# A change to a kernel

A Trainium2 kernel in raw Bass. Each change is traced through the code before it is run; then its result is given, and at the end why.

## The inputs

From the reference program:

~~~python
D_MODEL = 1024
BATCH = 1
SEQ = 256
DEPTH = 2
MEM_LEN = 256
EPS = 1e-6
D_FF = 2816
CONV_WIDTH = 3
CONV_CH = D_MODEL // 2
SWA_HEADS = 8
SWA_KV_HEADS = 2
SWA_HEAD_DIM = 64
WINDOW = 128
MOBA_HEADS = 8
MOBA_KV_HEADS = 4
MOBA_HEAD_DIM = D_MODEL // MOBA_HEADS
MOBA_BLOCK = 256
MOBA_TOPK = 3
MOBA_Q_CHUNK = 16
REL_BUCKETS = 32
REL_MAX_DIST = 128
REL_HEADS = SWA_HEADS
XA_HEADS = 4
XA_HEAD_DIM = 128
XA_W = XA_HEADS * XA_HEAD_DIM
N_EVEN = (DEPTH + 1) // 2
N_ODD = DEPTH // 2
SWA_Q_W = SWA_HEADS * SWA_HEAD_DIM
SWA_KV_W = SWA_KV_HEADS * SWA_HEAD_DIM
EVEN_IN = 3 * CONV_CH + SWA_Q_W + 2 * SWA_KV_W
EVEN_MIX = CONV_CH + SWA_Q_W
MOBA_Q_W = MOBA_HEADS * MOBA_HEAD_DIM
MOBA_KV_W = MOBA_KV_HEADS * MOBA_HEAD_DIM
ODD_IN = MOBA_Q_W + 2 * MOBA_KV_W
DEPTH_2 = 1
CHUNK = 64
D_PLE = 256
D_CONV = 512
CONV_WIDTH_2 = 31
N_HEADS_GLA = 4
D_GLA_K = 256
D_GLA_V = 512
HEAD_K = D_GLA_K // N_HEADS_GLA
HEAD_V = D_GLA_V // N_HEADS_GLA
GATE_RANK = 16
GATE_TAU = 16.0
def setup_inputs(seed=0):
    out = dict(first_inputs(seed))
    for name, value in second_inputs(seed + 1).items():
        if name != "x":
            out[name + "_2"] = value
    return out
def setup_inputs(seed=0):
    import zlib
    import numpy as np
    out = dict(_drawn_inputs(seed))
    spreads = {}
    factors = {'ffn1_norm': 3.516,
     'ev_sinks': 4.247,
     'xa_norm': 8.0,
     'mem_norm': 8.0,
     'ffn2_norm': 5.214,
     'conv_b_2': 3.878,
     'conv_ln_g_2': 3.096,
     'conv_ln_b_2': 8.0,
     'gate_b_2': 3.905,
     'gla_norm_2': 3.432,
     'ffn2_norm_2': 3.567,
     'ple_norm_2': 7.155}
    for name, (base, spread) in spreads.items():
        noise = np.random.default_rng([zlib.crc32(name.encode()), seed]).standard_normal(out[name].shape)
        drawn = base * np.exp(spread * noise) if base else spread * noise
        out[name] = __import__('jax').numpy.asarray(drawn.astype(out[name].dtype))
    for name, factor in factors.items():
        out[name] = (out[name] * factor).astype(out[name].dtype)
    return out
~~~

## The kernel

This version passes the check below. Parts that the changes do not touch are left out, as marked.

~~~python
from contextlib import ExitStack
import numpy as np
import concourse.bass as bass
from concourse import mybir
P = 128
T = 256
NT = T // P
D = 1024
KD = D // P
FF = 2816
UC = 256
NJ = FF // UC
# ... lines 13 to 20 left out
NAT_BEFORE_2 = 7 + 4 + 2 + 4
# ... lines 22 to 29 left out
ROWS, COLS, PAIRED, RANK, WIDE = "rows", "cols", "paired", "rank", "wide"
GATE_RANK = 16
CONV_TAPS = 31
CONV_GROUP = 32
CONV_STRIPS = P // CONV_GROUP
CONV_STEPS = 8
CONV_BANK = (0, 1, 2, 3)
GLU_WIDTH = 288
STRIP = 256 + CONV_STEPS - 1
SCORE_BANKS = ((6, 7), (0, 3))
OUT_BANKS = (6, 7)
F32 = mybir.dt.float32
F32R = mybir.dt.float32r
U32 = mybir.dt.uint32
ALU = mybir.AluOpType
ACT = mybir.ActivationFunctionType
AX = mybir.AxisListType
VECTORS, COL_OF, _at = [], {}, 0
for _input, _name, _n in (("ffn1_norm", "ffn1", 16), ("mem_norm", "mem", 8), ("mix_norm", "mix", 16),
# ... lines 49 to 55 stand in the diff
COL_OF["first_taps"] = _at
N_COLS = _at + 31
FIRST_COLS = 24
FIRST_ROWS = 16
def bucket_starts():
    d = np.arange(256)
    nf = np.maximum(d, 1).astype(np.float32)
    large = 16 + (np.log(nf / np.float32(16)) / np.float32(np.log(8.0)) * np.float32(16)).astype(np.int32)
    b = np.where(d < 16, d, np.minimum(large, 31))
# ... lines 65 to 72 left out
    def next(self, name, n=1):
        self.seen[name] += n
        self.eng.wait_ge(self.sems[name], self.seen[name])
    def skip(self, name, n):
        self.seen[name] += n
def build(nc, a, out):
# ... lines 79 to 153 left out
    with ExitStack() as ctx:
        def sb(name, shape, dt=F32):
            return ctx.enter_context(nc.sbuf_tensor(name, shape, dt))
        raw = sb("raw", [P, RAW, 2 * HALF])
        w_hi = sb("w_hi", [P, SPL, HALF], F32R)
        w_lo = sb("w_lo", [P, SPL, HALF], F32R)
        x = sb("x", [P, NT, D])
        xT = sb("xT", [P, KD, 2, T], F32R)
        xT_hi, xT_lo = xT[:, :, 0, :], xT[:, :, 1, :]
        yT_hi = sb("yT_hi", [P, KD, T], F32R)
        yT_lo = sb("yT_lo", [P, KD, T], F32R)
        memT_hi = sb("memT_hi", [P, KD, T], F32R)
        memT_lo = sb("memT_lo", [P, KD, T], F32R)
        hid_hi = sb("hid_hi", [P, 4, T], F32R)
        hid_lo = sb("hid_lo", [P, 4, T], F32R)
# ... lines 169 to 175 stand in the diff
        diag = sb("diag", [P, NT, P])
        scale_row = sb("scale_row", [P, T])
        small = sb("small", [P, 256])
        rank_w = sb("rank_w", [P, T])
        rank_x = sb("rank_x", [P, T])
        table = sb("table", [8, 32])
        spread = sb("spread", [8, 384])
        bank = ctx.enter_context(nc.psum_tensor("bank", [P, 8, 512], F32))
# ... lines 184 to 197 left out
        mem_in = arena[:, 8192:10240].rearrange("p (t d) -> p t d", t=NT)
        junk = arena[:, 0:1024]
        result = arena[:, 0:2048].rearrange("p (t d) -> p t d", t=NT)
# ... lines 201 to 208 left out
        v_sb = arena[:, 9216:10240].rearrange("p (t d) -> p t d", t=NT)
        mem_k = arena[:, 10240:11264].rearrange("p (h t) -> p h t", t=T)
        mem_v = arena[:, 11264:12288].rearrange("p (t d) -> p t d", t=NT)
        col_rows = arena[:, 2176:2560].rearrange("p (a c) -> p a c", a=3)
        swa_vT = arena[:, 8960:9216]
        swa_k, swa_v = k_sb[:, 0, :], arena[:, 9216:9472].rearrange("p (t d) -> p t d", t=NT)
# ... lines 215 to 219 left out
        PAD = CONV_TAPS - 1
# ... lines 221 to 225 left out
        g_v = arena[:, 4224:5248].rearrange("p (t d) -> p t d", t=NT)
        g_r = arena[:, 5248:6272].rearrange("p (t d) -> p t d", t=NT)
        g_z, g_l, g_cum = arena[:, 6272:6784], arena[:, 6784:7296], arena[:, 7296:7808]
        e_pos, e_neg, e_end = arena[:, 7808:8320], arena[:, 8320:8832], arena[:, 8832:9344]
        q_dec, q_neg = g_z, g_l
        k_neg, k_pos, k_end = arena[:, 9344:9856], arena[:, 9856:10368], arena[:, 10368:10880]
        k_nat = bias[:, 6:8, :].rearrange("p a c -> p (a c)")
        score = arena[:, 10880:11904].rearrange("p (h c) -> p h c", h=2)
        ones = arena[:, 11904:12032]
        ln_rstd = e_end[:, 0:T]
# ... lines 236 to 242 stand in the diff
        squares = arena[:, 7168:9216].rearrange("p (t d) -> p t d", t=NT)
        ple_gate = arena[:, 9216:11264].rearrange("p (t d) -> p t d", t=NT)
        groups_of_pair = 2 * CONV_STRIPS
        strips = [arena[:, at:at + groups_of_pair * STRIP].rearrange("p (g c) -> p g c", c=STRIP) for at in (7268, 2120)]
        def tap_weights(tile):
            m = (memT_lo if tile >= 2 else memT_hi)[:, :, :].rearrange("p k t -> p (k t)").bitcast(F32)
            return m[:, (tile % 2) * HALF:(tile % 2 + 1) * HALF].rearrange("p (j c) -> p j c", c=CONV_GROUP)
        spread_dram = nc.dram_tensor("spread_dram", [8, 384], F32).ap()
# ... lines 251 to 257 stand in the diff
            residual mean_sq mem_rstd_ready mem_normed diag_ready scale_psum scale_ready scaled xT_psum xT_hi_ready xT_lo_ready acc_ready
            gate_part_ready up_part_ready gate_summed up_summed gate_scaled up_scaled act_gate_ready hidden_ready hidden_hi_ready hidden_lo_ready
            q_ready proj_sb nat_sb vT_ready v_psum scores first_rows max_ready exp_ready probs_ready probT_psum probT_even probT_odd
            out_psum y_hi_ready y_lo_ready conv_v_ready conv_ready conv_tap dve_step act_step
            rank_psum decays gla_operands gla_scores score_ready kv_psum states_ready ln_ready
            k_nat_psum k_nat_ready glu_ready glu_stored first_strips_loaded second_strips_loaded conv_psum conv_evac o_square gated mean_psum var_in var_psum gate_ready gate_added with_gain first_guess pool_root ple_rstd_ready final_sq_ready final_rstd_ready act_result dve_result""".split()
        sem = {n: ctx.enter_context(nc.semaphore(n)) for n in names}
        raw_ready = [ctx.enter_context(nc.semaphore(f"raw_ready{i}")) for i in range(RAW)]
        block = ctx.enter_context(nc.Block())
        def d_bank(t, n):
# ... lines 268 to 294 left out
        def _(sp):
            def load(u, src, i=None):
# ... lines 297 to 314 left out
                if u == 0:
# ... lines 316 to 318 left out
                    for n in range(4):
                        part = slice(n * UC, (n + 1) * UC)
# ... lines 321 to 331 left out
            while u < len(units):
                if done < len(ffns) and u == ffns[done][0]:
# ... lines 334 to 340 left out
                    if u == 0:
                        sp.dma_start(mem_in[:, :, :], a["mem"][0].rearrange("(t p) d -> p t d", p=P))\
                            .then_inc(sem["mem_loaded"], 16)
                        sp.dma_start(sink, a["ev_sinks"].to_broadcast([P, 8])).then_inc(sem["sinks_loaded"], 16)
                        sp.dma_start(gain_row[:, :], a["final_norm"].rearrange("(a n) -> a n", a=1).to_broadcast([P, D]))\
# ... lines 346 to 364 left out
            for n in range(2):
                sp.wait_ge(sem["act_result"], n + 1)
                part = slice(n * 512, (n + 1) * 512)
                sp.dma_start(out_rows[:, 0, part], result[:, 0, part]).then_inc(sem["out_stored"], 16)
            sp.wait_ge(sem["dve_result"], 1)
            sp.dma_start(out_rows[:, 1, 512:D], result[:, 1, 512:D]).then_inc(sem["out_stored"], 16)
            sp.wait_ge(sem["out_stored"], 16 * 4)
        @block.gpsimd
        def _(pool):
# ... lines 374 to 381 left out
            with nc.allow_non_contiguous_dma(reason="1024 values by channel"):
                pool.dma_start(cols[:, FIRST_ROWS:FIRST_COLS], a["mem_norm"].rearrange("(k p) -> p k", p=P))\
# ... lines 384 to 386 left out
            for b in range(32):
                lo, hi = 256 - starts[b + 1], 256 - starts[b]
                last = pool.tensor_copy(spread[:, lo:hi], table[:, b:b + 1].to_broadcast([8, hi - lo]))
                last.then_inc(sem["spread_ready"], 1)
            pool.wait_ge(sem["spread_ready"], 32)
            pool.dma_start(spread_dram, spread[:, :]).then_inc(sem["spread_stored"], 16)
            pool.memset(col_rows[P - CONV_GROUP:P, 1, :], 0.0).then_inc(sem["rows_zero"], 1)
            for name, n, at in VECTORS[2:]:
                if name != "conv_w_2":
                    pool.dma_start(col_rows[at % P:at % P + n, at // P, :], rows_of_vector(a[name]))\
# ... lines 397 to 401 left out
            for r in range(CONV_STRIPS):
                taps = a["conv_w_2"][0, r * CONV_STEPS:min((r + 1) * CONV_STEPS, CONV_TAPS), :]
                n = taps.shape[0] * (4 * P // CONV_GROUP)
                pool.dma_start(col_rows[0:n, 1, r * CONV_GROUP:(r + 1) * CONV_GROUP],
                               taps.rearrange("j (s c) -> (j s) c", c=CONV_GROUP)).then_inc(sem["vectors_loaded"], 16)
            pool.wait_ge(sem["spread_stored"], 16)
            pool.dma_start(bass.AP(shift_dram.tensor, 0, [[8 * 512 + 1, P], [512, 8], [1, 384]]),
                           bass.AP(spread_dram.tensor, 0, [[0, P], [384, 8], [1, 384]])).then_inc(sem["spread_shifted"], 16)
            pool.wait_ge(sem["spread_shifted"], 16)
            by_distance = shift_dram[:, :, P - 1:P - 1 + T]
            pool.dma_start(bias[:, :, :], by_distance).then_inc(sem["bias_loaded"], 16)
            pool.wait_ge(sem["bias_loaded"], 16)
# ... lines 414 to 416 left out
            for n, m in enumerate((conv_c[:, 0, :], conv_u, conv_c[:, 1, :], conv_u, conv_b[:, 0, :], conv_b[:, 1, :])):
                pool.wait_ge(sem["nat_sb"], (1, 2, 4, 5, 6, 7)[n])
# ... lines 419 to 422 left out
            pool.dma_start(bias[:, :, :], by_distance).then_inc(sem["bias_loaded"], 16)
# ... lines 424 to 444 left out
            for half, m in enumerate((memT_hi, memT_lo)):
                m = m[:, :, :].rearrange("p k t -> p (k t)").bitcast(F32)
                for tile in range(1 - half, 2):
                    with pool.Fori(0, CONV_STEPS) as j:
                        for n in range(CONV_STRIPS):
                            tap = cols[:, bass.ds(16 * j + (w + 4 * (2 * half + tile) + n), 1)]
                            pool.tensor_tensor(m[:, bass.ds(j * (4 * g) + (tile * HALF + n * g), g)], one_of_group[:, :],
                                               tap.to_broadcast([P, g]), ALU.mult).then_inc(sem["tap_diags"], 1)
            pool.wait_ge(sem["scale_ready"], 8)
            for n in range(2):
                pool.wait_ge(sem["nat_sb"], NAT_BEFORE_2 + 1 + 2 * n)
# ... lines 456 to 479 left out
        def _(act):
            c = Counter(act, sem)
            v_next = [0]
            def split(i=None, v=None):
                v = v_next[0] if v is None else v
                if v >= n_half:
                    return
                slot = (v // 2) % RAW
                if v % 2 == 0:
                    need = landed[v // 2]
                    act.wait_ge(raw_ready[slot], need if i is None else need + 16 * LOOP_HALVES // 2 // RAW * i)
                if v >= SPL:
                    need = v - SPL + 1
                    act.wait_ge(sem["half_done"], need if i is None else need + LOOP_HALVES * i)
                src, hi, _ = raw_half(v)
                act.activation(hi, src, ACT.Copy).then_inc(sem["hi_ready"], 1)
                if i is None:
                    v_next[0] += 1
            def splits(n):
                for _ in range(n):
                    split()
# ... lines 501 to 528 left out
            def ffn_step(f, j, i=None, after_sums=None, after_hidden=None, after_low=None):
# ... lines 530 to 534 left out
                def gate_low():
                    act.wait_ge(sem["half_done"], plus(g_half + 2, LOOP_HALVES))
                    act.activation(gate_part[:, :, :], bank[:, 0:2, T:2 * T], ACT.Copy).then_inc(sem["gate_part_ready"], 1)
                def up_low():
                    act.wait_ge(sem["half_done"], plus(g_half + 4, LOOP_HALVES))
                    act.activation(up_part[:, :, :], bank[:, 2:4, T:2 * T], ACT.Copy).then_inc(sem["up_part_ready"], 1)
# ... lines 541 to 564 left out
                act.activation(hid_hi[:, 2 * jb:2 * jb + 2, :], hidden[:, jb, :].rearrange("p (s t) -> p s t", s=2),
                               ACT.Copy).then_inc(sem["hidden_hi_ready"], 1)
# ... lines 567 to 610 left out
            def evac(n, dst, b, func=ACT.Copy, src=None):
                act.wait_ge(sem["half_done"], n)
                src = bank[:, b, :] if src is None else src
                act.activation(dst, src, func).then_inc(sem["nat_sb"], 1)
            def evac_nat(n, dst, b, func=ACT.Copy):
# ... lines 616 to 618 left out
                last.then_inc(sem["nat_sb"], 1)
            def evac_rows(n, dst, b, scaled=True):
                for t in range(NT):
# ... lines 622 to 625 left out
                    act.activation(dst[:, t, :], bank[:, b + t, :], ACT.Copy, scale=rstd[:, t:t + 1] if scaled else 1.0)\
                        .then_inc(sem["nat_sb"], 1)
            def halves(m):
                return m.rearrange("p (s t) -> p s t", s=2)
            def evac_q(n, b):
                act.wait_ge(sem["half_done"], n)
                act.activation(q_sb[:, 2 * b:2 * b + 2, :], halves(bank[:, b, :]), ACT.Copy).then_inc(sem["q_ready"], 1)
            def softmax_exp(groups, sinks, from_psum=False):
                for g, (t, heads, nk) in enumerate(groups):
                    c.next("max_ready")
                    for n in range(len(heads)):
# ... lines 637 to 639 left out
                        last = act.activation(dst, src, ACT.Exp, bias=neg_max[:, m:m + 1],
                                              scale=q_scale[:, t:t + 1] if from_psum else 1.0,
# ... lines 642 to 647 left out
            def probT_copies(groups, which):
                for g in range(len(groups)):
                    c.next("probT_psum")
                    if g % 2 == which:
                        act.activation(probT[:, g, :], bank[:, PROBT_BANK[g], :], ACT.Copy)\
                            .then_inc(sem["probT_even"], 1)
            def y_hi(n_banks, dst):
                for n in range(n_banks):
                    c.next("out_psum")
                    d, s = dst(n)
                    act.activation(d, s, ACT.Copy).then_inc(sem["y_hi_ready"], 1)
# ... lines 659 to 661 left out
            for n in range(4):
                xT_his(COL_OF["ffn1"], xT_hi, ks=range(2 * n, 2 * n + 2))
# ... lines 664 to 668 left out
                last = act.activation(hi, src, ACT.Copy)
# ... lines 670 to 675 left out
            act.activation(hi, src, ACT.Copy).then_inc(sem["second_hi_ready"], 1)
            act.wait_ge(raw_ready[1], landed[1])
            src, hi, _ = both_halves(1, 4, KD)
            act.activation(hi, src, ACT.Copy).then_inc(sem["hi_ready"], 2)
            v_next[0] = 4
            def first_squares():
                split()
                for n in range(4):
                    act.wait_ge(sem[f"x{n}_loaded"], 16)
                for t in range(NT):
                    mean_square(t)
            ffn(after_low=first_squares)
            norm(COL_OF["mix"])
# ... lines 689 to 699 left out
            act.activation(swa_vT, bank[:, 5, 0:T], ACT.Copy).then_inc(sem["vT_ready"], 1)
            splits(1)
            c.next("v_psum")
            for t in range(NT):
                last = act.activation(swa_v[:, t, :], bank[:, 7, t * P:(t + 1) * P], ACT.Copy,
                                      scale=rstd[:, t:t + 1])
            last.then_inc(sem["nat_sb"], 1)
# ... lines 707 to 720 left out
            y_hi(4, lambda n: (yT_hi[:, 4 + 2 * (n % 2):6 + 2 * (n % 2), (n // 2) * P:(n // 2 + 1) * P],
                               bank[:, swa_y_bank(n // 2, n % 2), 0:T].rearrange("p (i q) -> p i q", i=2)))
            splits(2)
            for n in range(2):
                act.wait_ge(sem["conv_ready"], n + 1)
                act.activation(yT_hi[:, 2 * n:2 * n + 2, :], halves(conv_y[:, n, :]), ACT.Copy).then_inc(sem["y_hi_ready"], 1)
            splits(6)
            def cross(l):
                norm(COL_OF["xa"] + KD * l)
# ... lines 730 to 734 left out
                if l == 0:
                    for n in range(2):
                        evac(v + 6 + 2 * n, mem_k[:, 2 * n:2 * n + 2, :], 4 + n, src=halves(bank[:, 4 + n, :]))
# ... lines 738 to 744 left out
                y_hi(2, lambda n: (yT_hi[:, 2 * n:2 * n + 2, :], halves(bank[:, XA_BANK + n, :])))
                splits(4)
            cross(0)
            norm(COL_OF["ffn2"])
            ffn()
            norm(COL_OF["ffn1"] + KD)
            ffn()
            norm(COL_OF["mix"] + KD)
# ... lines 753 to 766 left out
            evac(v + 18, mem_k[:, 0:2, :], 6, src=halves(bank[:, 6, :]))
            splits(2)
            evac(v + 20, mem_k[:, 2:4, :], 7, src=halves(bank[:, 7, :]))
            probT_copies(MOBA_GROUPS, 0)
            y_hi(4, lambda n: (yT_hi[:, 4 * (n // 2):4 * (n // 2) + 4, (n % 2) * P:(n % 2 + 1) * P],
                               bank[:, y_bank(n % 2, n // 2), :].rearrange("p (i q) -> p i q", i=4)))
            splits(8)
            cross(1)
            norm(COL_OF["ffn2"] + KD)
            ffn()
            def second_squares():
                for t in range(NT):
                    c.next("residual", 2)
# ... lines 780 to 786 stand in the diff
            v = v_next[0] - LEAD
            splits(5)
            c.next("decays")
            act.activation(g_l, g_l, ACT.Exp).then_inc(sem["act_step"], 1)
            c.next("act_step")
            act.activation(g_l, g_l, ACT.Ln, bias=1.0).then_inc(sem["act_step"], 1)
            c.next("act_step")
            splits(1)
            c.next("decays")
            act.activation(e_pos, g_cum, ACT.Exp, scale=1.0 / 16)
            act.activation(e_neg, g_cum, ACT.Exp, scale=-1.0 / 16).then_inc(sem["act_step"], 1)
            c.next("act_step")
            c.next("decays")
            act.activation(e_end, e_end, ACT.Exp, scale=1.0 / 16)
            act.activation(decay, decay_in, ACT.Exp, scale=1.0 / 16).then_inc(sem["act_step"], 1)
            c.next("act_step")
            def glu_store(pair):
                act.wait_ge(sem["glu_ready"], pair + 1)
                rows = glu_dram.rearrange("(n p) c -> p n c", p=P)
                tiles = slice(2 * pair + 1 - pair, 2 * pair + 2)
                act.dma_start(rows[:, tiles, :], glu[:, tiles, :])\
                    .then_inc(sem["glu_stored"], 16)
            def strip_loads(pair, name):
                act.wait_ge(sem["glu_stored"], 16 * (pair + 1))
                first = 0 if pair else CONV_STRIPS
                for r in range(CONV_STRIPS):
                    at = (pair * groups_of_pair + first) * CONV_GROUP * GLU_WIDTH + r * CONV_STEPS
                    shifted = bass.AP(glu_dram.tensor, at, [[GLU_WIDTH, CONV_GROUP], [CONV_GROUP * GLU_WIDTH, groups_of_pair - first],
# ... lines 815 to 817 left out
            for n in range(2):
                evac(v + 8 + 4 * n, glu[:, 2 * n:2 * n + 2, PAD:PAD + T], 1 + 3 * n, src=halves(bank[:, 1 + 3 * n, :]))
# ... lines 820 to 824 left out
                act.activation(m, m, ACT.Sigmoid).then_inc(sem["nat_sb"], 1)
                splits(2)
            def conv_evac(tile):
                c.next("conv_psum")
                at = COL_OF["conv_b_2"] + tile
                act.activation(conv_acc[:, tile, :], bank[:, CONV_BANK[tile], 0:T], ACT.Identity,
                               bias=cols[:, at:at + 1]).then_inc(sem["conv_evac"], 1)
# ... lines 832 to 835 left out
            act.activation(k_nat, bank[:, 4, :], ACT.Copy).then_inc(sem["k_nat_ready"], 1)
# ... lines 837 to 839 left out
            evac_rows(v + 18, g_v, 1)
            evac_nat(v + 20, g_r[:, :, 0:T], 5, func=ACT.Silu)
            splits(2)
            c.next("out_psum")
            for h in range(2):
                act.activation(score[:, h, :], bank[:, OUT_BANKS[h], :], ACT.Square).then_inc(sem["o_square"], 1)
            conv_evac(1)
            conv_evac(2)
# ... lines 848 to 854 stand in the diff
            for pair in (slice(0, 2), slice(2, 4)):
                c.next("ln_ready")
                for n in range(pair.start, pair.stop):
                    g, b = COL_OF["ln_g_2"] + n, COL_OF["ln_b_2"] + n
                    last = act.activation(conv_acc[:, n, :], centred[:, n, :], ACT.Silu, scale=cols[:, g:g + 1],
                                          bias=cols[:, b:b + 1])
                last.then_inc(sem["act_step"], 1)
                c.next("act_step")
                act.activation(yT_hi[:, pair, :], conv_acc[:, pair, :], ACT.Copy).then_inc(sem["y_hi_ready"], 1)
            splits(4)
            act.dma_start(p_in[:, :, :], a["p_2"][0, 0].rearrange("(t p) c -> p t c", p=P)).then_inc(sem["p_loaded"], 16)
            norm(COL_OF["ffn2_2"])
            ffn()
            norm(COL_OF["ple_2"])
            splits(10)
            def gate(t, c0, c1):
                act.activation(ple_gate[:, t, c0:c1], bank[:, 2 * t + c0 // 512, c0 % 512:c0 % 512 + c1 - c0], ACT.Sigmoid,
                               scale=rstd[:, t:t + 1]).then_inc(sem["gate_ready"], 1)
            def square(t, c0, c1, part):
                act.wait_ge(sem["gate_added"], part + 1)
                act.activation(squares[:, t, c0:c1], x[:, t, c0:c1], ACT.Square, scale=1.0 / 32,
# ... lines 876 to 892 left out
            for part in (slice(0, 512), slice(512, D)):
                act.activation(result[:, 0, part], result[:, 0, part], ACT.Copy, scale=final_rstd[:, 0:1])\
# ... lines 895 to 897 left out
            act.activation(result[:, 1, 0:512], result[:, 1, 0:512], ACT.Copy, scale=final_rstd[:, 1:2])\
                .then_inc(sem["act_result"], 1)
            act.wait_ge(sem["act_result"], 3)
            act.dma_start(out_rows[:, 1, 0:512], result[:, 1, 0:512]).then_inc(sem["out_stored"], 16)
        @block.vector
        def _(dve):
            c = Counter(dve, sem)
            v_next = [0]
            def link(ins, name="dve_step"):
                ins.then_inc(sem[name], 1)
                c.next(name)
            def split(i=None, v=None):
                v = v_next[0] if v is None else v
                if v >= n_half:
                    return
                dve.wait_ge(sem["hi_ready"], v + 1 if i is None else v + 1 + LOOP_HALVES * i)
                src, hi, lo = raw_half(v)
                dve.tensor_tensor(lo, src, hi.bitcast(F32), ALU.subtract).then_inc(sem["lo_ready"], 1)
                if i is None:
                    v_next[0] += 1
            def splits(n):
                for _ in range(n):
                    split()
            def rsqrt(dst, src, tmp, tmp2, done="dve_step"):
                link(dve.tensor_scalar(src, src, EPS, None, ALU.add))
                link(dve.tensor_scalar(tmp.bitcast(U32), src.bitcast(U32), 1, None, ALU.logical_shift_right))
                link(dve.tensor_scalar(dst.bitcast(U32), tmp.bitcast(U32), -1.0, float(0x5F3759DF), ALU.mult, ALU.add))
                link(dve.tensor_tensor(tmp, dst, dst, ALU.mult))
                link(dve.tensor_tensor(tmp, tmp, src, ALU.mult))
                link(dve.scalar_tensor_tensor(tmp2, tmp, -10.0 / 3, tmp, ALU.add, ALU.mult))
                link(dve.tensor_scalar(tmp2, tmp2, 0.375, 1.875, ALU.mult, ALU.add))
# ... lines 929 to 931 left out
                link(dve.scalar_tensor_tensor(dst, tmp, 1.5, dst, ALU.add, ALU.mult), done)
# ... lines 933 to 935 left out
            def gain_of(gain, k):
                return both_gains[:, k:k + 1] if gain == "both" else cols[:, gain + k:gain + k + 1]
            def xT_los(gain, hi, lo, by_bank=False, ks=range(KD)):
                for k in ks:
# ... lines 940 to 946 left out
                    last = dve.scalar_tensor_tensor(lo[:, k, :], src, gain_of(gain, k),
                                                    hi[:, k, :].bitcast(F32), ALU.mult, ALU.subtract)
                    if not by_bank or k % 2:
                        last.then_inc(sem["xT_lo_ready"], 1)
            def norm(gain, scale, n_done, q_factor=None, n_splits=0, with_root=True):
                xT_los(gain, xT_hi, xT_lo, ks=range(4))
                dve.wait_ge(sem["half_done"], n_done)
                residual_part(1, 1, scale)
                splits(n_splits)
                xT_los(gain, xT_hi, xT_lo, ks=range(4, KD))
                split()
# ... lines 958 to 961 left out
            def diagonal():
                for t in range(NT):
                    last = dve.tensor_scalar(diag[:, t, :], ident[:, :], rstd[:, t:t + 1], None, ALU.mult)
                last.then_inc(sem["diag_ready"], 1)
            def first_norm():
                dve.wait_ge(sem["gain_loaded"], 16)
                for t in range(NT):
                    for n in range(2):
                        part = slice(n * 512, (n + 1) * 512)
# ... lines 971 to 980 left out
            def scaled(n, dst, b):
                dve.wait_ge(sem["half_done"], n)
                dve.tensor_tensor(dst, halves(bank[:, b, :]), scale_row[:, None, :].to_broadcast([P, 2, T]), ALU.mult)\
                    .then_inc(sem["proj_sb"], 1)
            def residual_part(t, n, scale):
                part = x[:, t, n * 512:(n + 1) * 512]
                dve.scalar_tensor_tensor(part, d_bank(t, n), scale, part, ALU.mult, ALU.add)\
                    .then_inc(sem["residual"], 1)
            def add_residual(scale, between=None):
                for t, n in ((0, 0), (1, 0), (0, 1)):
                    c.next("acc_ready")
                    residual_part(t, n, scale)
                    if between is not None and (t, n) == (0, 0):
                        between()
            def ffn_step(f, j, i=None, after_hidden=None, late=False, after_sum=None):
# ... lines 996 to 1002 left out
                def gate_sum():
                    dve.wait_ge(sem["gate_part_ready"], plus(f.j0 + j + 1, 2))
                    dve.tensor_tensor(gate, bank[:, 0:2, 0:T], gate_part[:, :, :], ALU.add).then_inc(sem["gate_summed"], 1)
                def up_sum():
                    dve.wait_ge(sem["up_part_ready"], plus(f.j0 + j + 1, 2))
                    dve.tensor_tensor(up, bank[:, 2:4, 0:T], up_part[:, :, :], ALU.add).then_inc(sem["up_summed"], 1)
# ... lines 1009 to 1089 left out
            def halves(m):
                return m.rearrange("p (s t) -> p s t", s=2)
# ... lines 1092 to 1134 left out
            def y_lo(n_banks, dst):
                for n in range(n_banks):
                    c.next("y_hi_ready")
                    lo, src, hi = dst(n)
                    dve.tensor_tensor(lo, src, hi.bitcast(F32), ALU.subtract).then_inc(sem["y_lo_ready"], 1)
# ... lines 1140 to 1142 left out
            def vector_columns():
                c.next("vectors_psum")
                link(dve.tensor_copy(cols[:, FIRST_COLS:N_COLS], bank[:, 0, FIRST_COLS:N_COLS]))
                g, final = COL_OF["ffn1_2"], COL_OF["final"]
# ... lines 1147 to 1163 left out
            dve.tensor_tensor(lo, src, hi.bitcast(F32), ALU.subtract).then_inc(sem["second_lo_ready"], 1)
            dve.wait_ge(sem["hi_ready"], 4)
            src, hi, lo = both_halves(1, 4, KD)
            dve.tensor_tensor(lo, src, hi.bitcast(F32), ALU.subtract).then_inc(sem["lo_ready"], 2)
# ... lines 1168 to 1235 left out
            def cross(l, end):
# ... lines 1237 to 1245 left out
                y_lo(2, lambda n: (yT_lo[:, 2 * n:2 * n + 2, :], halves(bank[:, XA_BANK + n, :]),
                                   yT_hi[:, 2 * n:2 * n + 2, :]))
                v = v_next[0] - LEAD
                splits(3)
                add_residual(1.0, between=split)
                return v + 5
            end = cross(0, end)
            norm(COL_OF["ffn2"], scale=1.0, n_done=end)
            diagonal()
            end = ffn()
            norm(COL_OF["ffn1"] + KD, scale=0.5, n_done=end)
            diagonal()
            end = ffn()
            norm(COL_OF["mix"] + KD, scale=0.5, n_done=end, q_factor=128.0 ** -0.5)
# ... lines 1260 to 1267 left out
            dve.wait_ge(sem["bias_loaded"], 32)
# ... lines 1269 to 1283 left out
            y_lo(4, lambda n: (yT_lo[:, 4 * (n // 2):4 * (n // 2) + 4, (n % 2) * P:(n % 2 + 1) * P],
                               bank[:, y_bank(n % 2, n // 2), :].rearrange("p (i q) -> p i q", i=4),
                               yT_hi[:, 4 * (n // 2):4 * (n // 2) + 4, (n % 2) * P:(n % 2 + 1) * P]))
            v = v_next[0] - LEAD
            splits(7)
            add_residual(1.0, between=split)
            end = cross(1, v + 9)
            norm(COL_OF["ffn2"] + KD, scale=1.0, n_done=end)
            diagonal()
            end = ffn()
            norm("both", scale=0.5, n_done=end)
            end = ffn(late=True)
            norm(COL_OF["mix_2"], scale=0.5, n_done=end)
# ... lines 1297 to 1302 left out
            scaled(v + 4, halves(g_q), 1)
# ... lines 1304 to 1308 left out
            for i in range(2):
                g = COL_OF["gate_b_2"] + i
                link(dve.tensor_scalar(g_z[:, i * T:(i + 1) * T], bank[:, 7, i * T:(i + 1) * T], cols[:, g:g + 1],
                                       None, ALU.add))
            link(dve.scalar_tensor_tensor(g_l, g_z, -1.0, g_z, ALU.mult, ALU.min), "decays")
            split()
            c.next("act_step", 2)
            link(dve.scalar_tensor_tensor(g_z, g_z, 0.0, g_l, ALU.min, ALU.subtract))
            dve.tensor_tensor_scan(g_cum[:, 0:T], reset, g_z[:, 0:T], 0.0, ALU.mult, ALU.add)
            link(dve.tensor_tensor_scan(g_cum[:, T:2 * T], reset, g_z[:, T:2 * T], 0.0, ALU.mult, ALU.add), "decays")
            chunks = g_cum.rearrange("p (n c) -> p n c", c=64)
            link(dve.tensor_copy(decay_in, chunks[:, :, 63]))
            link(dve.tensor_tensor(e_end.rearrange("p (n c) -> p n c", c=64), decay_in[:, :, None].to_broadcast([P, 8, 64]),
                                   chunks, ALU.subtract), "decays")
            split()
            P1 = PROJ_BEFORE_2
            scaled(v + 6, halves(g_k), 3)
# ... lines 1326 to 1336 left out
            def glu_product(n):
                dve.wait_ge(sem["nat_sb"], NAT_BEFORE_2 + 2 + 2 * n)
                dve.wait_ge(sem["scaled"], 6 + n + 1)
                s = slice(2 * n, 2 * n + 2)
                link(dve.tensor_tensor(glu[:, s, PAD:PAD + T], glu[:, s, PAD:PAD + T], sig_b[:, s, :], ALU.mult),
                     "glu_ready")
            w, at = COL_OF["first_taps"], COL_OF["conv_b_2"]
            def taps(lo, hi):
                for j in range(lo, hi):
                    if j == 0:
                        link(dve.tensor_scalar(conv_acc[:, 0, :], glu[:, 0, 0:T], cols[:, w:w + 1], cols[:, at:at + 1],
                                               ALU.mult, ALU.add), "conv_tap")
                    else:
                        link(dve.scalar_tensor_tensor(conv_acc[:, 0, :], glu[:, 0, j:j + T], cols[:, w + j:w + j + 1],
                                                      conv_acc[:, 0, :], ALU.mult, ALU.add), "conv_tap")
# ... lines 1352 to 1356 left out
            for m, banks in zip((low_mask, up_mask), SCORE_BANKS):
                for h in range(2):
                    dst = score[:, h, :].rearrange("p (n t) -> p n t", n=4)
                    mask = m.bitcast(U32)[:, None, :].to_broadcast([P, 4, P])
# ... lines 1361 to 1363 left out
            taps(0, 10)
            splits(2)
            taps(10, 13)
            c.next("kv_psum")
            link(dve.tensor_copy(state[:, 0, :], bank[:, 6, 0:T]))
            for i in range(2):
                s = slice(i * P, (i + 1) * P)
                link(dve.scalar_tensor_tensor(state[:, 1, s], state[:, 0, s], decay[:, 4 * i + 1:4 * i + 2],
                                              bank[:, 7, s], ALU.mult, ALU.add))
            for i in range(2):
                s = slice(i * P, (i + 1) * P)
                last = dve.scalar_tensor_tensor(state[:, 2, s], state[:, 1, s], decay[:, 4 * i + 2:4 * i + 3],
# ... lines 1376 to 1389 stand in the diff
                                       AX.X, ALU.add))
            link(dve.tensor_scalar(o_ms, o_ms, 1.0 / P, None, ALU.mult))
            rsqrt(o_rstd, o_ms, small[:, 200:208], small[:, 220:228])
            dve.wait_ge(sem["conv_psum"], 1)
            by_head = o_nat.rearrange("p t (i h d) -> p h t i d", i=2, h=2)
            for h in range(2):
# ... lines 1396 to 1413 stand in the diff
            link(dve.tensor_scalar(u.bitcast(U32), square.bitcast(U32), 1, None, ALU.logical_shift_right))
            link(dve.tensor_scalar(y.bitcast(U32), u.bitcast(U32), -1.0, float(0x5F3759DF), ALU.mult, ALU.add))
            link(dve.tensor_tensor(u, y, y, ALU.mult))
            link(dve.tensor_tensor(u, u, square, ALU.mult))
            link(dve.scalar_tensor_tensor(u, u, -10.0 / 3, u, ALU.add, ALU.mult))
            link(dve.scalar_tensor_tensor(y, u, 5.0, y, ALU.add, ALU.mult))
            link(dve.tensor_tensor(u, y, y, ALU.mult))
            link(dve.tensor_tensor(u, u, square, ALU.mult))
            link(dve.scalar_tensor_tensor(ln_rstd, u, -64.0 / 3, y, ALU.add, ALU.mult))
            pairs = (slice(0, 2), slice(2, 4))
            for pair in pairs:
                dve.scalar_tensor_tensor(centred[:, pair, :], centred[:, pair, :], -ROOT_SCALE,
                                         ln_rstd[:, None, :].to_broadcast([P, 2, T]), ALU.mult, ALU.mult)\
                    .then_inc(sem["ln_ready"], 1)
            split()
            y_lo(2, lambda n: (yT_lo[:, pairs[n], :], conv_acc[:, pairs[n], :], yT_hi[:, pairs[n], :]))
            splits(5)
            add_residual(1.0, between=split)
            norm(COL_OF["ffn2_2"], scale=1.0, n_done=v + 30)
            diagonal()
            end = ffn()
            norm(COL_OF["ple_2"], scale=0.5, n_done=end, with_root=False)
# ... lines 1436 to 1440 left out
            def gated(t, c0, c1, part):
                gate = ple_gate[:, t, c0:c1]
                dve.wait_ge(sem["gate_ready"], part + 1)
                link(dve.tensor_tensor(gate, gate, d_bank(t, c0 // 512)[:, c0 % 512:c0 % 512 + c1 - c0], ALU.mult))
                dve.tensor_tensor(x[:, t, c0:c1], x[:, t, c0:c1], gate, ALU.add).then_inc(sem["gate_added"], 1)
# ... lines 1446 to 1449 left out
            def root(base, last):
                square, y, u = (final_tmp[:, n:n + 1] for n in (1, 2, 3))
                link(dve.tensor_scalar(square, last, base, None, ALU.add))
                link(dve.tensor_scalar(u.bitcast(U32), square.bitcast(U32), 1, None, ALU.logical_shift_right))
                link(dve.tensor_scalar(y.bitcast(U32), u.bitcast(U32), -1.0, float(0x5F3759DF), ALU.mult, ALU.add))
                link(dve.scalar_tensor_tensor(u, y, square, y, ALU.mult, ALU.mult))
                link(dve.scalar_tensor_tensor(u, u, -10.0 / 3, u, ALU.add, ALU.mult))
                link(dve.scalar_tensor_tensor(y, u, 5.0, y, ALU.add, ALU.mult))
                link(dve.scalar_tensor_tensor(u, y, square, y, ALU.mult, ALU.mult))
                link(dve.scalar_tensor_tensor(final_rstd[:, 1:2], u, -64.0 / 3, y, ALU.add, ALU.mult),
# ... lines 1460 to 1467 left out
            link(dve.scalar_tensor_tensor(square, final_sq[:, 0:1], EPS, final_sq[:, 1:2], ALU.add, ALU.add))
            link(dve.tensor_scalar(u.bitcast(U32), square.bitcast(U32), 1, None, ALU.logical_shift_right))
            dve.tensor_scalar(y.bitcast(U32), u.bitcast(U32), -1.0, float(0x5F3759DF), ALU.mult, ALU.add)\
# ... lines 1471 to 1476 left out
            link(dve.scalar_tensor_tensor(base, final_sq[:, 2:3], EPS, final_sq[:, 3:4], ALU.add, ALU.add))
# ... lines 1478 to 1483 left out
        def _(pe):
# ... lines 1485 to 1497 left out
            X, Y, MEM, HID = (xT_hi, xT_lo), (yT_hi, yT_lo), (memT_hi, memT_lo), (hid_hi, hid_lo)
# ... lines 1499 to 1515 left out
            def two_units(before_last=None):
                vs = [take() for _ in range(4)]
# ... lines 1518 to 1539 left out
            def take():
                v_next[0] += 1
                return v_next[0] - 1
            def col_unit(b, xs):
                for f in range(2):
                    transposed(take(), bank[:, b, f * T:(f + 1) * T], xs)
            def nat_unit(b, xs):
                v = take()
                split_ready(take(), None)
                slot = v % SPL
                for t in range(NT):
# ... lines 1551 to 1567 left out
            def row_half(v, out_of, ys, tile, start, stop, i=None, before_second=None):
                split_ready(v, i)
                for t in range(NT):
                    if t == 1 and before_second is not None:
                        before_second()
                    for n in range(2):
                        last = products(out_of(t, n), tuple(m[:, tile, t * P:(t + 1) * P] for m in ys),
                                        w_cols(v, n, 512), start, stop)
                last.then_inc(sem["half_done"], 1)
# ... lines 1577 to 1709 left out
            def values(groups, v_of, out_of, last_of):
                for g, (t, heads, nk) in enumerate(groups):
                    c.next("probT_odd" if g % 2 else "probT_even")
                    for n, h in enumerate(heads):
# ... lines 1714 to 1717 left out
                        if (t, h) in last_of:
                            last.then_inc(sem["out_psum"], 1)
# ... lines 1720 to 1727 left out
            def memory(part):
# ... lines 1729 to 1731 left out
                for k in range(4 * part, 4 * part + 4):
                    for t in range(NT):
                        at = (k % 2) * T + t * P
# ... lines 1735 to 1737 left out
            def transpose_p():
                pe.wait_ge(sem["p_loaded"], 16)
# ... lines 1740 to 1743 left out
                last.then_inc(sem["out_psum"], 1)
# ... lines 1745 to 1839 left out
            for b in (6, 7):
                c.next("nat_sb")
# ... lines 1842 to 1846 left out
            c.next("y_lo_ready", 2)
            for tile in range(4):
                row_half(take(), d_bank, Y, tile, tile == 0, False)
            c.next("y_lo_ready", 2)
            for tile in (4, 5):
                row_half(take(), d_bank, Y, tile, False, False)
            last_rows(take(), Y, 6)
            take()
# ... lines 1855 to 1857 left out
            rank_v = (take(), take())
            q_v = (take(), take())
# ... lines 1860 to 1879 left out
            transposed(take(), bank[:, 3, 0:T], X)
            scale_broadcast(7)
            transposed(take(), bank[:, 3, T:2 * T], X)
# ... lines 1883 to 1894 left out
            for banks, (k, q) in zip(SCORE_BANKS, ((k_neg, q_dec), (k_pos, q_neg))):
                c.next("gla_operands")
                for tt in range(NT):
                    for i in range(2):
                        at = (2 * tt + i) * P
                        for h in range(2):
                            last = pe.matmul(bank[:, banks[h], at:at + P], tile_at(k, i, tt, h), tile_at(q, i, tt, h),
# ... lines 1902 to 1904 left out
            c.next("nat_sb", 3)
            for tt in range(NT):
# ... lines 1907 to 1925 left out
            c.next("nat_sb", 3)
            c.next("k_nat_ready")
            for ch in (0, 2, 1):
                tt, r = ch // 2, ch % 2
                for h in range(2):
                    for i in range(2):
                        head = 2 * i + h
                        at = (2 * tt + i) * P if r == 0 else i * P
                        last = pe.matmul(bank[64 * h:64 * h + 64, 6 + r, at:at + P],
                                         k_nat[64 * r:64 * r + 64, (2 * tt + i) * P + 64 * h:(2 * tt + i) * P + 64 * h + 64],
                                         g_v[64 * r:64 * r + 64, tt, head * P:(head + 1) * P], start=True, stop=True)
# ... lines 1937 to 1940 left out
            for tt in range(NT):
                for i in range(2):
                    at = (2 * tt + i) * P
                    for h in range(2):
                        head = 2 * i + h
                        pe.matmul(bank[:, OUT_BANKS[h], at:at + P], score[:, h, at:at + P],
                                  g_v[:, tt, head * P:(head + 1) * P], start=at == 0, stop=False, skip_group_check=True)
            for tt, chunks in ((1, (2, 3)), (0, (1,))):
                for i in range(2):
                    at = (2 * tt + i) * P
                    for ch in chunks:
                        r = ch % 2
                        for h in range(2):
                            last = pe.matmul(bank[64 * r:64 * r + 64, OUT_BANKS[h], at:at + P],
# ... lines 1955 to 1957 left out
            last.then_inc(sem["out_psum"], 1)
# ... lines 1959 to 1963 left out
            for head in range(4):
                for tt in range(NT):
                    at = (head % 2) * T + tt * P
                    last = pe.transpose(bank[:, OUT_BANKS[head // 2], at:at + P], o_nat[:, tt, head * P:(head + 1) * P],
                                        ident[:, :])
                if head % 2:
                    last.then_inc(sem["out_psum"], 1)
            c.next("conv_evac", 3)
            for n in (1, 2, 3, 0):
                if n == 0:
                    pe.wait_ge(sem["conv_tap"], CONV_TAPS)
                last = pe.matmul(bank[:, 1, 0:T], ones, conv_acc[:, n, :], start=n == 1, stop=n == 0)
# ... lines 1976 to 1985 stand in the diff
            c.next("y_lo_ready")
            for tile in (0, 1):
                row_half(take(), d_bank, Y, tile, False, False)
            c.next("y_lo_ready")
            last_rows(take(), Y, 2)
            take()
            ffn(first_up=transpose_p)
            def gate_bank(t, n):
                return bank[:, 2 * t + n, :]
            for tile in range(4):
                v = take()
                split_ready(v, None)
                for t in range(NT):
# ... lines 1999 to 2007 left out
            for tile in range(2):
                row_half(take(), d_bank, Y, tile, tile == 0, tile == 1)
            vs = [take() for _ in range(4)]
            split_ready(vs[-1], None)
            for t in range(NT):
# ... lines 2013 to 2034 left out
~~~

## The check

Each version is built for the chip and then run in the instruction-level simulator with its race detector on. The run must end, and the outputs must be finite and agree with the reference within bounds. A version can fail by a data race, a semaphore race, a deadlock, NaN or inf, wrong values, a read of memory that it has not written, or a refusal by the build. The simulator fills memory that was never written with NaN and refuses most reads of bytes that still belong to an earlier tile.

## Change 1, to the kernel above

~~~diff
--- before.py
+++ after.py
@@ -49,7 +49,8 @@
                           ("xa_norm", "xa", 16), ("ffn2_norm", "ffn2", 16), ("ffn1_norm_2", "ffn1_2", 8),
                           ("mix_norm_2", "mix_2", 8), ("ffn2_norm_2", "ffn2_2", 8), ("ple_norm_2", "ple_2", 8),
                           ("ev_conv_w", "conv_w", 12), ("conv_b_2", "conv_b_2", 4), ("conv_ln_g_2", "ln_g_2", 4),
-                          ("conv_ln_b_2", "ln_b_2", 4), ("conv_w_2", "conv_w_2", 128), ("gate_b_2", "gate_b_2", 2), ("final_norm", "final", 8)):
+                          ("conv_ln_b_2", "ln_b_2", 4), ("conv_w_2", "conv_w_2", 128), ("gate_b_2", "gate_b_2", 2), ("final_norm", "final", 8),
+                          ("gla_norm_2", "gla_2", 4)):
     VECTORS.append((_input, _n, _at))
     COL_OF[_name] = _at
     _at += _n
@@ -169,7 +170,7 @@
         arena = sb("arena", [P, 12288])
         bias = sb("bias", [P, 8, T])
         gain_row = sb("gain_row", [P, D])
-        cols = sb("cols", [P, 300])
+        cols = sb("cols", [P, 304])
         ident = sb("ident", [P, P])
         unit_sq = sb("unit_sq", [P, P])
         one_of_group = sb("one_of_group", [P, CONV_GROUP])
@@ -236,7 +237,6 @@
         low_mask, up_mask = arena[:, 12032:12160], arena[:, 12160:12288]
         state = bias[:, 0:3, :]
         reset = bias[:, 3, :]
-        gla_gain = bias[:, 4:6, :].rearrange("p a c -> p (a c)")
         sq_c = arena[:, 0:1024].rearrange("p (n c) -> p n c", n=4)
         o_nat = arena[:, 9344:10368].rearrange("p (t d) -> p t d", t=NT)
         p_in = arena[:, 6144:6656].rearrange("p (t c) -> p t c", t=NT)
@@ -251,7 +251,7 @@
         shift_dram = nc.dram_tensor("shift_dram", [P, 8, 512], F32).ap()
         glu_dram = nc.dram_tensor("glu_dram", [4 * P, GLU_WIDTH], F32).ap()
         names = """vectors_loaded first_gains_loaded mem_gain_loaded first_gains_psum x0_loaded x1_loaded x2_loaded x3_loaded first0_loaded first1_loaded first2_loaded second_part_loaded first_hi_ready first_lo_ready second_hi_ready second_lo_ready mem_loaded table_loaded sinks_loaded gain_loaded rank_loaded
-            p_loaded gla_gain_loaded spread_stored spread_shifted bias_loaded out_stored
+            p_loaded spread_stored spread_shifted bias_loaded out_stored
             pool_const spread_ready bias_masked gla_const rank_zero rows_zero tap_diags
             vectors_psum cols_ready
             hi_ready lo_ready half_done
@@ -780,7 +780,6 @@
                     mean_square(t)
                 act.dma_start(gain_row[:, :], a["final_norm_2"].rearrange("(a n) -> a n", a=1).to_broadcast([P, D]))\
                     .then_inc(sem["gain_loaded"], 16)
-                act.dma_start(gla_gain, a["gla_norm_2"].to_broadcast([P, 512])).then_inc(sem["gla_gain_loaded"], 16)
             norm("both")
             ffn(second_squares)
             norm(COL_OF["mix_2"])
@@ -848,7 +847,13 @@
             evac_nat(v + 22, g_r[:, :, T:2 * T], 4, func=ACT.Silu)
             splits(2)
             conv_evac(3)
-            y_hi(2, lambda n: (yT_hi[:, 4 + 2 * n:6 + 2 * n, :], halves(bank[:, OUT_BANKS[n], :])))
+            for n in range(2):
+                c.next("out_psum")
+                for i in range(2):
+                    head = 2 * n + i
+                    at = COL_OF["gla_2"] + head
+                    act.activation(yT_hi[:, 4 + head, :], bank[:, OUT_BANKS[n], i * T:(i + 1) * T], ACT.Copy,
+                                   scale=cols[:, at:at + 1]).then_inc(sem["y_hi_ready"], 1)
             c.next("var_in")
             act.activation(sq_c[:, :, :], centred[:, :, :], ACT.Square).then_inc(sem["var_in"], 1)
             splits(3)
@@ -1376,14 +1381,7 @@
                                                 bank[:, 6, T + i * P:T + (i + 1) * P], ALU.mult, ALU.add)
             last.then_inc(sem["states_ready"], 1)
             splits(2)
-            dve.wait_ge(sem["gla_gain_loaded"], 16)
-            def gate_gain(n):
-                dve.wait_ge(sem["nat_sb"], NAT_BEFORE_2 + 7 + n)
-                part = slice(n * T, (n + 1) * T)
-                link(dve.tensor_tensor(g_r[:, :, part], g_r[:, :, part],
-                                       gla_gain[:, None, part].to_broadcast([P, NT, T]), ALU.mult))
-            gate_gain(0)
-            taps(13, 21)
+            taps(13, 22)
             c.next("o_square", 2)
             for h in range(2):
                 link(dve.tensor_reduce(o_ms[:, 4 * h:4 * h + 4], score[:, h, :].rearrange("p (n t) -> p n t", n=4),
@@ -1396,18 +1394,26 @@
                 src = bank[:, OUT_BANKS[h], :].rearrange("p (t i d) -> p t i d", t=2, i=2)
                 rs = o_rstd[:, 4 * h:4 * h + 4].rearrange("p (t i) -> p t i", t=2)[:, :, :, None]
                 link(dve.tensor_tensor(by_head[:, h], src, rs.to_broadcast([P, 2, 2, P]), ALU.mult))
-            taps(21, 26)
-            gate_gain(1)
+            taps(22, 25)
             for n in range(2):
+                dve.wait_ge(sem["nat_sb"], NAT_BEFORE_2 + 7 + n)
                 part = o_nat[:, :, n * T:(n + 1) * T]
                 dve.tensor_tensor(part, part, g_r[:, :, n * T:(n + 1) * T], ALU.mult).then_inc(sem["gated"], 1)
-            taps(26, CONV_TAPS)
-            y_lo(2, lambda n: (yT_lo[:, 4 + 2 * n:6 + 2 * n, :], halves(bank[:, OUT_BANKS[n], :]),
-                               yT_hi[:, 4 + 2 * n:6 + 2 * n, :]))
+            taps(25, CONV_TAPS)
+            for head in range(4):
+                if head % 2 == 0:
+                    c.next("y_hi_ready", 2)
+                at = COL_OF["gla_2"] + head
+                dve.scalar_tensor_tensor(yT_lo[:, 4 + head, :], bank[:, OUT_BANKS[head // 2], head % 2 * T:(head % 2 + 1) * T],
+                                         cols[:, at:at + 1], yT_hi[:, 4 + head, :].bitcast(F32), ALU.mult, ALU.subtract)\
+                    .then_inc(sem["y_lo_ready"], 1)
             c.next("mean_psum")
             dve.tensor_tensor(centred[:, :, :], conv_acc[:, :, :], bank[:, 1, None, 0:T].to_broadcast([P, 4, T]),
                               ALU.subtract).then_inc(sem["var_in"], 1)
-            splits(2)
+            split()
+            c.next("var_in", 2)
+            dve.tensor_tensor(sq_c[:, 0:2, :], sq_c[:, 0:2, :], sq_c[:, 2:4, :], ALU.add).then_inc(sem["var_in"], 1)
+            split()
             c.next("var_psum")
             square, y, u = k_end[:, 0:T], k_end[:, T:2 * T], e_end[:, T:2 * T]
             link(dve.tensor_scalar(square, bank[:, 2, 0:T], EPS, None, ALU.add))
@@ -1976,10 +1982,10 @@
             last.then_inc(sem["mean_psum"], 1)
             c.next("nat_sb", 2)
             c.next("y_lo_ready")
-            row_half(take(), d_bank, Y, 4, True, False, before_second=lambda: c.next("y_lo_ready"))
-            c.next("var_in", 2)
-            for n in range(4):
-                last = pe.matmul(bank[:, 2, 0:T], ones, sq_c[:, n, :], start=n == 0, stop=n == 3)
+            row_half(take(), d_bank, Y, 4, True, False, before_second=lambda: c.next("y_lo_ready", 3))
+            c.next("var_in", 3)
+            for n in range(2):
+                last = pe.matmul(bank[:, 2, 0:T], ones, sq_c[:, n, :], start=n == 0, stop=n == 1)
             last.then_inc(sem["var_psum"], 1)
             for tile in (5, 6, 7):
                 row_half(take(), d_bank, Y, tile, False, False)
~~~

### Trace

1. The diff, hunk by hunk.
   - `VECTORS` gains `("gla_norm_2","gla_2",4)`.
   - `cols` grows from 300 to 304.
   - The `gla_gain` view of `bias`, its semaphore and its DMA go.
   - On ScalarE, `y_hi(2, ...)` becomes four copies, each scaled by a `cols` column, with four increments of `y_hi_ready`.
   - On VectorE, `gate_gain` goes, the taps are regrouped, and the `nat_sb` waits move into the `gated` loop.
   - `y_lo` becomes four `scalar_tensor_tensor` with four `y_lo_ready`.
   - A `sq_c` add with a third `var_in` is added between two `split()`.
   - On TensorE, `before_second` takes 3, `var_in` takes 3, and the ones-matmuls fall from four to two.

2. Column numbering. The running sums are 16, 24, 40, 56, 72, 80, 88, 96, 104, 116 (conv_w), 120, 124, 128, 256 (conv_w_2), 258, 266 (final), 270 (gla_2). So `gla_2` is 266..269, `first_taps` is 270 and `N_COLS` is 301, which 304 holds. `bank[:, 0, FIRST_COLS:N_COLS]` stays inside 512 columns. Growth is 16 bytes a partition.

3. Who writes columns 266..269? `for name, n, at in VECTORS[2:]` now also issues `col_rows[10:14, 2, :]`. `final` holds rows 2..9 there, and the taps start at 14 if their unprinted DMA uses `COL_OF["first_taps"]`. `col_rows` has three planes, so plane 2 exists. Then `cols[:, FIRST_COLS:N_COLS]` is copied from bank 0, covering 266..269. The total awaited on `vectors_loaded` and the row count of the transpose are in lines left out; no printed line contradicts them.

4. Does the gain mean the same thing? Before, element `head*128+d` of the 512-wide row multiplied `g_r` along the free axis. Now `o_nat[:, tt, head*P:(head+1)*P]` is transposed, so partition d of block `head` is channel `head*128+d`. A vector row of 128 transposed to a column gives `cols[d, 266+head]`, the same channel. Gating is a plain product, so applying the gain after it changes only rounding.

5. `head` against bank. TensorE writes head into `OUT_BANKS[head // 2]` at `(head % 2)*T`. ScalarE reads `OUT_BANKS[n]`, `i*T`, with `head = 2*n+i`; VectorE reads `head % 2 * T`. Trips: head 0 bank 6 columns 0..255, head 1 bank 6 256..511, head 3 bank 7 256..511. All agree. Copy with a `[P,1]` scale is the form `evac_rows` uses, and the Trainium skill's ScalarE page gives scale as an immediate or a per-partition pointer. The VectorE op has one PSUM tensor input, an SBUF pointer scalar and an SBUF tensor, so the one-PSUM-input rule of the PSUM page is kept.

6. `y_hi_ready`. Relative to the prior total B, heads make B+1..B+4, and VectorE waits B+2 before head 0 and B+4 before head 2. The later pair copies make B+5, B+6, and `y_lo(2, ...)` takes one each. Could VectorE read bank 6 while ScalarE does? B+2 means both bank 6 copies are complete, and the same for bank 7 at B+4. One engine makes all increments, so no count is ambiguous.

7. `y_lo_ready` on TensorE. The first `c.next` waits for head 0, and `row_half(..., 4, ...)` at t=0 reads tile 4 only, which is head 0. Before t=1 it waits for three more, hence all four. Later pairs: one and one, matching `y_lo(2)`. Could t=0 overwrite bank 6 while VectorE still reads head 1? That needs `d_bank(0, n)` to be 6 or 7; its body is left out. `gate_bank` uses `2*t+n` over banks 0..3 alongside `d_bank`, and `c.next("nat_sb", 2)` ahead of t=0 waits for the evacuations of banks 5 and 4. This suggests t=0 is 4, 5 and t=1 is 6, 7. The wait for all four then covers both.

8. Removed `gate_gain`. Its waits were `nat_sb` at `NAT_BEFORE_2 + 7 + n`; the `gated` loop now carries the same values. Count on ScalarE: glu four, `g_v` two, `g_r` first half 7, second half 8. VectorE therefore reads `g_r` only once written. `o_nat` was written by linked ops ahead. No other printed line waits on `gla_gain_loaded`, and that name is gone from its list.

9. Taps: (0,10), (10,13), (13,22), (22,25), (25,31) cover 31 once, and TensorE waits `CONV_TAPS` = 31. Each is linked.

10. `var_in`. VectorE `centred` makes 1; ScalarE waits 1, squares, makes 2; VectorE waits 2, adds in place, makes 3; TensorE waits 3. Each step depends on the previous, so each value has one meaning. The add writes `sq_c[:,0:2]` exactly over its first input, and `sq_c[:,2:4]` is untouched. Two matmuls over tiles 0 and 1 sum the four squares; `start=n == 0, stop=n == 1` is closed.

11. Is there a cycle? VectorE waits `var_in` 2 between two splits. ScalarE's square needs only `centred`, which precedes that wait, and it stands ahead of ScalarE's `splits(3)`. The second VectorE split is delayed by ScalarE alone, never by TensorE's `var_psum`. TensorE's `row_half` of tile 4 before its `var_in` wait may need that split, and it still arrives. `centred` is rewritten only after `var_psum`, so after the square.

12. Forecast. No printed line yields a fault. The riskiest new access is t=0 of tile 4 starting after head 0 alone; `c.next("y_lo_ready", 3)` before t=1 closes it if t=1 owns banks 6 and 7. The unseen load count is the other residue. A pass is expected.

Verdict before the run: it passes the check (chance of passing: 86 in 100).

### Result

The version passed the check. It also gave the right result on a Trainium2 chip.

## Why change 1 passed

A near version failed with a data race:

~~~text
PsumBankConflict: PSUM bank conflict (core 0): DVE READ(bank) and the earlier Activation READ(bank) both use PSUM bank 6, partitions 0-31, and nothing orders them: the earlier instruction is Activation instruction #918 and engine DVE is only synchronized with Activation instructions through #917.
Prior Instruction I-2672 : ACT Activation out=[dt.float32r@yT_hi_set+1280:[[2048, 128], [1, 256]]] in=[dt.float32@bank_set+3328:[[4096, 128], [1, 256]], 0, dt.float32@cols_set+267:[[304, 128], [1, 1]], 0] func=ActivationFunctionType.Copy  update:S[y_hi_ready]++1
[cut]
~~~

From that version to this one:

~~~diff
--- before.py
+++ after.py
@@ -1402,5 +1402,6 @@
             taps(25, CONV_TAPS)
             for head in range(4):
-                c.next("y_hi_ready")
+                if head % 2 == 0:
+                    c.next("y_hi_ready", 2)
                 at = COL_OF["gla_2"] + head
                 dve.scalar_tensor_tensor(yT_lo[:, 4 + head, :], bank[:, OUT_BANKS[head // 2], head % 2 * T:(head % 2 + 1) * T],
~~~

The riskiest place is the split evacuation of banks 6 and 7. Before the change, one ScalarE copy covered a whole bank and one `y_hi_ready` increment released VectorE. Now two copies read each bank, one per head, and each increments. VectorE keeps clear with `if head % 2 == 0: c.next("y_hi_ready", 2)`: both copies of a bank are complete before either VectorE read of it starts.

The near version waited `c.next("y_hi_ready")` for each head. VectorE could then read head 0 in bank 6 columns 0..255 after one increment, while ScalarE copied head 1 from columns 256..511 of the same bank. The message names that copy: `bank_set+3328` is 6*512+256, `yT_hi_set+1280` is tile 5 and `cols_set+267` is the gain of head 1. VectorE was synchronized only through #917; the copy is #918.

The rule comes from the Trainium skill's PSUM page and the message agrees: two engines may not use one bank and quadrant at once, reads against reads and disjoint columns included. The near version on a chip is not run; that page measured such ScalarE and VectorE reads raising the collision error.

The trace in hindsight. The forecast was right. Step 6 decided it: it asked whether VectorE could read bank 6 beside ScalarE, and closed it with B+2 for bank 6 and B+4 for bank 7, exactly the lines that differ in the near version. Step 3 rested on left-out lines for the `vectors_loaded` total and the transpose's row count, and step 7 guessed the body of `d_bank`. The pass settles those doubts as far as the simulator checks them, and the printed message confirms column 267 for head 1, in line with step 2.

To carry over. When one engine's copy of a PSUM bank is split into several with an increment each, check that a second engine reading that bank waits for all copies of the bank, not just the copy of the columns it reads.
